# A change to a kernel

A Trainium2 kernel in raw Bass. Each change is traced through the code before it is run; then its result is given, and at the end why.

## The inputs

From the reference program:

~~~python
D_MODEL = 2048
BATCH = 1
SEQ = 256
DEPTH = 1
N_MEM = 256
BRANCH_W = 1024
N_BRANCH = 3
CHUNK = 128
SG_GROUPS = 8
SG_GROUP_W = BRANCH_W // SG_GROUPS
SSM_GROUP_W = 16
SSM_GROUPS = BRANCH_W // SSM_GROUP_W
SSM_STATE = 64
XA_HEADS = 4
XA_HEAD_DIM = BRANCH_W // XA_HEADS
N_IN = 7 * BRANCH_W + N_BRANCH * D_MODEL
EPS = 1e-6
DT_MIN = 1e-3
DT_MAX = 1e-1
EIG_CLIP = 1e-4
N_MIXERS = 2
GRID_W = 64
N_HEADS = 16
HEAD_DIM = D_MODEL // N_HEADS
WIN_H_MAX = 8
WIN_W = 16
CONV_WIDTH = 31
D_FF = 4 * D_MODEL
N_CONV_LAYERS = (DEPTH + N_MIXERS - 1) // N_MIXERS
N_NA_LAYERS = DEPTH // N_MIXERS
NORM_EPS = 1e-5
_drawn_inputs = setup_inputs
def setup_inputs(seed=0):
    out = dict(first_inputs(seed))
    for name, value in second_inputs(seed + 1).items():
        if name != "x":
            out[name + "_2"] = value
    return out
def setup_inputs(seed=0):
    import zlib
    import numpy as np
    out = dict(_drawn_inputs(seed))
    spreads = {}
    factors = {'mem_norm_g': 8.0,
     'sg_ln_g': 18.998,
     'sg_ln_b': 64.0,
     'ssm_a_re': 64.0,
     'ssm_a_im': 27.88,
     'ssm_log_dt': 28.112,
     'ssm_b_re': 38.296,
     'ssm_b_im': 38.296,
     'ssm_c_re': 37.992,
     'ssm_c_im': 38.536,
     'glu_w': 16.614,
     'glu_b': 64.0,
     'norm_mix_g_2': 6.061,
     'norm_ffn_g_2': 3.997,
     'final_norm_g_2': 7.809,
     'conv_b_pw1_2': 6.134,
     'conv_b_dw_2': 10.161,
     'conv_ln_g_2': 5.571,
     'conv_ln_b_2': 6.591,
     'conv_b_pw2_2': 4.078,
     'sg_b': 3.342}
    for name, (base, spread) in spreads.items():
        noise = np.random.default_rng([zlib.crc32(name.encode()), seed]).standard_normal(out[name].shape)
        drawn = base * np.exp(spread * noise) if base else spread * noise
        out[name] = __import__('jax').numpy.asarray(drawn.astype(out[name].dtype))
    for name, factor in factors.items():
        out[name] = (out[name] * factor).astype(out[name].dtype)
    return out
~~~

## The kernel

This version passes the check below. Parts that the changes do not touch are left out, as marked.

~~~python
import math
from contextlib import ExitStack
import numpy as np
import concourse.bass as bass
from concourse import mybir
F32 = mybir.dt.float32
F32R = mybir.dt.float32r
I32 = mybir.dt.int32
ALU = mybir.AluOpType
ACT = mybir.ActivationFunctionType
AX = mybir.AxisListType.X
T = 256
# ... lines 13 to 22 left out
NCONST = _n
class Job:
    def __init__(self, stage, t, kind, name, idx, nch):
# ... lines 26 to 31 stand in the diff
    held = [None] * 4
    b = 0
# ... lines 34 to 44 stand in the diff
                if j.stage not in ("p2", "dn"):
                    counts["half"] += 1
                    j.half = counts["half"]
            else:
                counts["evac"] += len(j.banks)
                j.evac = counts["evac"]
            jobs.append(j)
        for i in range(members[0].nch):
            for j in members:
                steps.append((j, i))
                j.end = len(steps)
# ... lines 56 to 108 left out
STEP, JOBS = plan()
NC = len(STEP)
ENDED = {j.end: j for j in JOBS}
AT = {(j.stage, j.t): j for j in JOBS}
def end(stage, t):
    return AT[stage, t].end
# ... lines 115 to 121 stand in the diff
    LOW_G[_c] = LOW_G.get(_c - 1, 0) + (_c in ON_POOL)
# ... lines 123 to 134 stand in the diff
    def wait_ge(self, sem, v):
        if self.seen.get(id(sem), 0) < v:
            self.e.wait_ge(sem, v)
            self.seen[id(sem)] = v
    def own(self):
        self.n += 1
        return 1
# ... lines 142 to 145 left out
def taps_plan():
    lanes, nxt, done, have, at, n_done = {}, 0, set(), 0, {}, 0
# ... lines 148 to 187 left out
def _build(nc, a, out, ctx):
    def sem(name):
        return ctx.enter_context(nc.semaphore(name))
    ctx.enter_context(nc.sbuf_tensor("arena", [128, 212800 // 4], F32))
    base = 16512
    def at(name, off, n, dt=F32):
        return nc.alloc_sbuf_tensor_at(name, [128, n], dt, offset=base + off)[:, :]
    K1 = 1024
# ... lines 196 to 198 left out
    o_YX = o_YA + 16 * K1
    o_YB = o_YX + 16 * K1
    o_X = o_YB + 16 * K1
# ... lines 202 to 209 left out
    def pair2(name, off):
        return at(name, off, 512).rearrange("p (r t) -> p r t", r=2)
    Hr = tiles("Hr", o_H, 32, F32R)
    Yr = tiles("Yr", o_YA, 48, F32R)
    Xf = tiles("Xf", o_X, 16)
    Mf = tiles("Mf", o_M, 16)
    cst = at("cst", o_C, NCONST)
    o = o_C + NCONST * 4
    ones = at("ones", o, 128)
    ident = at("ident", o + 512, 128)
    small = at("small", o + 1024, 64)
    o += 1024 + 256
    assert o + 6 * 1024 <= 212800, o
    scr = [at(f"scr{i}", o + i * 1024, T) for i in range(4)]
    Pb = [at(f"Pb{i}", o + (4 + i) * 1024, T) for i in range(2)]
    Vn = at("Vn", o_F, 2048).rearrange("p (m n) -> p m n", m=2)
    uT = tiles("uT", o_F + 8 * K1, 8)
    Bs = at("Bs", o_F + 16 * K1, 2048).rearrange("p (r t n) -> p r t n", r=2, t=8)
    Cs = at("Cs", o_F + 24 * K1, 2048).rearrange("p (r k n) -> p r k n", r=2, k=32)
    tab = at("tab", o_F + 32 * K1, 2048).rearrange("p (s w k n) -> p s w k n", s=2, w=2, k=32)
    sq0 = tiles("sq0", o_YB, 16)
# ... lines 231 to 243 stand in the diff
    KT = tiles("KT", o_X + 8 * K1, 8)
    vn = at("vn", o_M, 2048).rearrange("p (c n) -> p c n", c=2)
    zb = tiles("zb", o_M + 8 * K1, 8)
    pT = at("pT", o_YX, 512).rearrange("p (m t) -> p m t", m=2)
    F0 = tiles("F0", o_F, 16)
    upad = [at(f"upad{i}", o_F + 28 * K1 + i * 1152, 286) for i in range(4)]
    F1 = tiles("F1", o_H, 16)
    extra = [at(f"extra{i}", o_F + (33 + i) * K1, T) for i in range(2)]
    dg = [[at(f"dg{i}{h}", oo, 31 * 128, F32R).rearrange("p (j n) -> p j n", j=31) for h, oo in enumerate(both)]
          for i, both in enumerate(((o_YA, o_YA + 31 * 512), (o_YA + 62 * 512, o_F)))]
    ub = [[at(f"ub{i}{h}", o_F + 33 * K1 + (2 * i + h) * 1152, 286, F32R) for h in range(2)] for i in range(2)]
    w62 = [at(f"w62{i}", o_F + 38 * K1 + i * 256, 62, d) for i, d in enumerate((F32R, F32))]
    keep = [at(f"keep{i}", o_F + 16 * K1 + i * K1, T) for i in range(4)]
    scrB = [at(f"scrB{i}", o_F + 20 * K1 + i * K1, T) for i in range(8)]
    bank = [ctx.enter_context(nc.psum_tensor(f"bank{i}", [128, 512], F32))[:, :] for i in range(8)]
# ... lines 259 to 277 left out
        return cst[:, off:off + 1]
    def cvs(name):
# ... lines 280 to 285 stand in the diff
    s_cst0, s_cst, s_bc, s_sg, s_out = sem("s_cst0"), sem("s_cst"), sem("s_bc"), sem("s_sg"), sem("s_out")
    s_x = [sem(f"s_x{i}") for i in range(4)]
    s_mem = [sem(f"s_mem{i}") for i in range(4)]
    s_xa = [sem(f"s_xagain{i}") for i in range(4)]
    s_v, s_a, s_p = sem("s_v"), sem("s_a"), sem("s_p")
    s_hi, s_low_v, s_low_g, s_mm = sem("s_hi"), sem("s_low_v"), sem("s_low_g"), sem("s_mm")
    s_half, s_comb, s_evac = sem("s_half"), sem("s_comb"), sem("s_evac")
# ... lines 293 to 295 left out
    s_xn, s_hh, s_hl = sem("s_xn"), sem("s_hh"), sem("s_hl")
    s_mq, s_mn, s_mh, s_ml = sem("s_mq"), sem("s_mn"), sem("s_mh"), sem("s_ml")
    s_u = sem("s_u")
    s_ang, s_sin, s_s5 = sem("s_ang"), sem("s_sin"), sem("s_s5")
    s_tab, s_bu, s_m, s_n, s_n4, s_cy, s_s5y = (sem("s_tab"), sem("s_bu"), sem("s_m"), sem("s_n"), sem("s_n4"),
                                               sem("s_cy"), sem("s_s5y"))
# ... lines 302 to 310 left out
    s_sc, s_max, s_exp, s_soft, s_tr, s_pt, s_pv, s_o = (sem("s_sc"), sem("s_max"), sem("s_exp"), sem("s_soft"),
# ... lines 312 to 331 left out
    def sync(e):
# ... lines 333 to 347 left out
        for c in range(1, NC + 1):
            if c + RAW - 1 < NC:
                w.wait_ge(s_mm, c)
# ... lines 351 to 354 left out
            if c in (8, 12):
                e.dma_start(Bs[:, c // 4 - 2, :, :], a["BT"][:, c // 4 - 2, :, :]).then_inc(s_bc, 16)
            if c in (10, 14):
                e.dma_start(Cs[:, c // 4 - 2, :, :], a["CT"][:, c // 4 - 2, :, :]).then_inc(s_bc, 16)
# ... lines 359 to 370 left out
    def gpsimd(e):
        w = Waits(e)
        def low(c):
            if c not in ON_POOL:
                return
# ... lines 376 to 394 stand in the diff
            e.tensor_tensor(cs[:, 0, :], cs[:, 0, :], wpt[:, 1, :], ALU.subtract)
            e.tensor_tensor(cs[:, 1, :], cs[:, 1, :], wpt[:, 0, :], ALU.add).then_inc(s_tab, 1)
# ... lines 397 to 400 left out
        for c in range(1, NC):
# ... lines 402 to 407 left out
            if c == S5:
                tables(0)
            if S5 <= c < S5 + 31 * S5_STEP and (c - S5) % S5_STEP == 0:
                tables((c - S5) // S5_STEP + 1)
    def scalar(e):
        w = Waits(e)
        def high(c):
            w.wait_ge(s_raw[c % RAW], 16 * (c // RAW + 1))
            if c >= WN:
                w.wait_ge(s_mm, c - WN + 1)
# ... lines 418 to 421 left out
        def half(j, dst, **kw):
            w.wait_ge(s_mm, j.end)
            e.activation(dst, bank[j.banks[0]][:, T:2 * T], ACT.Copy, **kw).then_inc(s_half, 1)
# ... lines 425 to 430 left out
        def evac(j):
# ... lines 432 to 434 left out
            elif j.stage == "q":
                w.wait_ge(s_hl, 8)
                half(j, qT[:, t, :], scale=1.0 / 16)
            elif j.stage == "av":
                w.wait_ge(s_mm, j.end)
                w.wait_ge(s_ml, 8)
                for i in range(2):
# ... lines 442 to 448 stand in the diff
                w.wait_ge(s_z, 4)
                for i in range(2):
                    e.activation(Vn[:, i, t * 512:t * 512 + 512], bank[j.banks[i]], ACT.Copy).then_inc(s_evac, 1)
            elif j.stage == "au":
# ... lines 453 to 455 left out
            elif j.stage == "ag":
# ... lines 457 to 459 left out
                w.wait_ge(s_mm, end("v", 1))
                gated(j, t, ya)
            elif j.stage in ("g0", "g2", "g1"):
                if j.stage == "g0":
# ... lines 464 to 466 left out
                elif j.stage == "g2":
                    w.wait_ge(s_gl, 16)
                    if t >= 2:
                        w.wait_ge(s_mg, 16 + t - 1)
# ... lines 471 to 476 stand in the diff
            elif j.stage == "b0":
                w.wait_ge(s_gm, 8)
                half(j, Mf[:, t, :])
            elif j.stage == "b2":
# ... lines 481 to 484 left out
            elif j.stage == "xg":
# ... lines 486 to 491 left out
            elif j.stage == "glu":
# ... lines 493 to 498 left out
            elif j.stage == "bg":
                w.wait_ge(s_glu, 8)
# ... lines 501 to 507 stand in the diff
                if t >= 4:
                    w.wait_ge(s_mg, 32 + t - 3)
                half(j, kept(j))
            elif j.stage == "out":
# ... lines 512 to 518 stand in the diff
                half(j, kept(j))
            elif j.stage == "a":
                w.wait_ge(s_mm, j.end)
# ... lines 522 to 524 left out
                e.activation(kept(j), bank[j.banks[0]][:, 0:T], ACT.Identity, bias=cv("bpw1", t)).then_inc(s_evac, 1)
            elif j.stage == "gt":
                w.wait_ge(s_mm, j.end)
# ... lines 528 to 530 left out
                e.activation(kept(j), bank[j.banks[0]][:, 0:T], ACT.Tanh, scale=0.5,
                             bias=hb[:, t:t + 1]).then_inc(s_evac, 1)
# ... lines 533 to 544 left out
            elif j.stage == "up":
# ... lines 546 to 552 left out
                w.wait_ge(s_mm, FFN + 64 * q)
# ... lines 554 to 560 left out
                e.activation(scrB[t % 8], Xf[:, t - 48, :], ACT.Square).then_inc(s_oq, 1)
        def softmax(c):
            h, i = divmod(c - ATT, 12)
# ... lines 564 to 569 stand in the diff
                w.wait_ge(s_tr, n + 1)
                w.wait_ge(s_mm, end("v", 1))
                e.activation(pT[:, :, s * 128:s * 128 + 128], bank[7][:, 256:512].rearrange("p (m t) -> p m t", m=2),
                             ACT.Copy).then_inc(s_pt, 1)
            elif i >= 10:
                n = 2 * h + i - 10
                w.wait_ge(s_pv, n + 1)
                e.activation(qT[:, n, :], bank[7][:, 0:T], ACT.Copy).then_inc(s_o, 1)
        def norm_v(c):
# ... lines 579 to 589 left out
                                 ACT.Sqrt).then_inc(s_vroot, 1)
            elif c in (LN_V + 4, LN_V + 5):
                i = c - LN_V - 4
# ... lines 593 to 599 stand in the diff
                w.wait_ge(s_tr, 8)
                if t >= 2:
                    w.wait_ge(s_gy, t - 1)
# ... lines 603 to 606 left out
            elif i == 4:
                w.wait_ge(s_gy, t + 1)
                w.wait_ge(s_mm, end("b0", 15))
                e.activation(gp.hi[:, t, :], uT[:, t, :], ACT.Copy, scale=0.5).then_inc(s_gph, 1)
        def out_first(t):
            j = AT["out", t]
# ... lines 613 to 622 left out
        def post(c):
# ... lines 624 to 627 left out
            for t in range(16):
                w.wait_ge(s_mx, t + 1)
                w.wait_ge(s_mm, c)
# ... lines 631 to 645 left out
        def norm_conv():
            for i, bk in enumerate((6, 0)):
                w.wait_ge(s_cmm, i + 1)
                e.activation(Mf[:, 14 + i, :], bank[bk][:, 0:T], ACT.Identity, bias=cv("bdw", 14 + i)).then_inc(s_cpe, 1)
            e.preload_act_table(ACT.Sqrt)
            for n, (t0, nt) in enumerate(((0, 4), (4, 4), (8, 4), (14, 2), (12, 2))):
                w.wait_ge(s_ctr, n + 1)
                w.wait_ge(s_mm, P1_END)
                e.activation(F1[:, t0:t0 + nt, :], Mf[:, t0:t0 + nt, :], ACT.Square).then_inc(s_lsq, 1)
            w.wait_ge(s_lnm, 1)
            e.activation(m1, bank[7][:, 0:T], ACT.Copy).then_inc(s_m1, 1)
# ... lines 657 to 680 left out
        for c in range(1, NC + 1):
# ... lines 682 to 698 left out
            if MEM_N + 1 <= c < MEM_N + 9:
                u = 2 * (c - MEM_N - 1)
                w.wait_ge(s_mn, u // 2 + 1)
                w.wait_ge(s_mm, end("bx", 7))
                e.activation(mp.hi[:, u:u + 2, :], Mf[:, u:u + 2, :], ACT.Copy).then_inc(s_mh, 1)
            if c == S5_SIN:
# ... lines 705 to 708 left out
                e.activation(tab[:, :, 0, :, :], angt.rearrange("p (s k n) -> p s k n", s=2, k=32),
                             ACT.Sin).then_inc(s_sin, 1)
            if LN_V < c < Z:
# ... lines 712 to 718 stand in the diff
                w.wait_ge(s_mg, 32 + t + 1)
                w.wait_ge(s_mm, end("glu", 7))
                e.activation(mgp.hi[:, t, :], Mf[:, t, :], ACT.Copy, scale=0.5).then_inc(s_mgh, 1)
# ... lines 722 to 737 left out
            if c == PIVOT:
                w.wait_ge(s_piv, 1)
                e.activation(mA, bank[7][:, 0:T], ACT.Copy, scale=2.0).then_inc(s_mA, 1)
# ... lines 741 to 745 left out
    def vector(e):
        w = Waits(e)
        def low(c):
# ... lines 749 to 751 left out
            e.tensor_tensor(wl[:, c % RAW, :], raw[:, c % RAW, :], wh[:, c % WN, :].bitcast(F32),
                            ALU.subtract).then_inc(s_low_v, 1)
# ... lines 754 to 760 left out
        def rstd(n, dst, eps):
            w.wait_ge(s_mean, n)
            e.tensor_scalar(dst, bank[7][:, 0:T], eps, None, ALU.add).then_inc(s_eps, 1)
            w.wait_ge(s_root, n)
            e.reciprocal(dst, dst).then_inc(s_rstd, 1)
        def scaled(i, buf, gname, r, s_scaled, s_high, pair, s_low):
# ... lines 767 to 770 left out
            if i >= 2:
                u = 2 * i - 4
                w.wait_ge(s_high, i - 1)
                e.tensor_tensor(pair.lo[:, u:u + 2, :], buf[:, u:u + 2, :], pair.hi[:, u:u + 2, :].bitcast(F32),
                                ALU.subtract).then_inc(s_low, 1)
        def add_half(j, dst):
            w.wait_ge(s_half, j.half)
            e.tensor_tensor(dst, dst, bank[j.banks[0]][:, 0:T], ALU.add).then_inc(s_comb, 1)
        def gated(j, n, other, pair, scale=None):
# ... lines 780 to 784 left out
            if scale is None:
                e.tensor_tensor(pair.lo[:, j.t, :], s, pair.hi[:, j.t, :].bitcast(F32), ALU.subtract).then_inc(s_gl, 1)
            else:
                e.scalar_tensor_tensor(pair.lo[:, j.t, :], s, scale, pair.hi[:, j.t, :].bitcast(F32), ALU.mult,
                                       ALU.subtract).then_inc(s_gl, 1)
        def evac(j):
            t, bk = j.t, bank[j.banks[0]]
            if j.stage == "bx":
# ... lines 793 to 795 left out
                e.tensor_tensor(uT[:, t, :], uT[:, t, :], r_x, ALU.mult).then_inc(s_u, 1)
# ... lines 797 to 813 left out
            elif j.stage == "b0":
# ... lines 815 to 817 left out
                e.scalar_tensor_tensor(Mf[:, t, :], kept(AT["g0", t]), 1.0, Mf[:, t, :], ALU.add,
                                       ALU.mult).then_inc(s_mg, 1)
            elif j.stage in ("b2", "b1"):
                n = (16 if j.stage == "b2" else 32) + t + 1
                gate = kept(AT["g2" if j.stage == "b2" else "g1", t])
# ... lines 823 to 826 left out
                w.wait_ge(s_v, w.n)
                w.wait_ge(s_mg, n - 16)
                e.tensor_tensor(Mf[:, t, :], Mf[:, t, :], kept(j), ALU.add).then_inc(s_mg, 1)
            elif j.stage == "xg":
                add_half(j, kept(j))
                gated(j, 8 + t, qT[:, t, :], yx)
            elif j.stage == "glu":
                add_half(j, kept(j))
                w.wait_ge(s_comb, j.comb)
                e.tensor_scalar(kept(j), kept(j), cv("glub", t), 0.5, ALU.add, ALU.mult).then_inc(s_glb, 1)
# ... lines 837 to 845 left out
            elif j.stage == "gt":
                if t == 0:
                    e.tensor_scalar(hb, cvs("bpw1")[:, 16:32], 0.5, None, ALU.mult).then_inc(s_hb, 1)
                taps(("before", j.end))
                w.wait_ge(s_evac, j.evac)
# ... lines 851 to 857 left out
                if t >= 14:
                    w.wait_ge(s_uh, t - 13)
                    w.wait_ge(s_pad, t + 1)
                    e.tensor_tensor(ub[t - 14][1][:, 0:286], upad[t % 4], ub[t - 14][0][:, 0:286].bitcast(F32),
                                    ALU.subtract).then_inc(s_ul, 1)
            elif j.stage == "p2":
                w.wait_ge(s_mm, j.end)
# ... lines 865 to 870 left out
                e.scalar_tensor_tensor(h2.lo[:, t, :], Xf[:, t, :], cv("ffn", t), h2.hi[:, t, :].bitcast(F32), ALU.mult,
                                       ALU.subtract).then_inc(s_h2l, 1)
# ... lines 873 to 878 left out
            elif j.stage == "up":
# ... lines 880 to 888 left out
                e.tensor_tensor(hid.lo[:, t % 16, :], s, hid.hi[:, t % 16, :].bitcast(F32),
                                ALU.subtract).then_inc(s_hidl, 1)
            elif j.stage == "dn":
                x = Xf[:, t % 16, :]
                w.wait_ge(s_mm, j.end)
# ... lines 894 to 917 left out
        def vexp(dst, x, t1, t2):
# ... lines 919 to 934 left out
            for i, c in enumerate((1 / 720, 1 / 120, 1 / 24, 1 / 6, 0.5, 1.0)):
                w.wait_ge(s_v, w.n)
                e.scalar_tensor_tensor(dst, dst, c, x, ALU.add, ALU.mult).then_inc(s_v, w.own())
                if i == 0:
                    e.tensor_tensor(t1, t1, t2, ALU.subtract).then_inc(s_v, w.own())
# ... lines 940 to 947 left out
                w.wait_ge(s_v, w.n)
                e.tensor_tensor(dst, dst, x, ALU.mult).then_inc(s_v, w.own())
# ... lines 950 to 956 stand in the diff
            e.tensor_scalar(V(4), cvs("are"), -1e-4, None, ALU.min).then_inc(s_v, w.own())
            w.wait_ge(s_v, w.n)
            e.tensor_tensor(V(5), V(4), V(1), ALU.mult).then_inc(s_v, w.own())
            e.tensor_tensor(V(6), cvs("aim"), V(1), ALU.mult).then_inc(s_v, w.own())
            yield from vexp(V(7), V(5), V(2), V(3))
            yield from reduce_angle(V(6), V(2))
            w.wait_ge(s_v, w.n)
            e.tensor_scalar(V(8), V(6), 16.0, None, ALU.mult).then_inc(s_v, w.own())
            yield from reduce_angle(V(8), V(2))
            an = ang.rearrange("p (s k n) -> p s k n", s=2, k=32)
            io = cvs("iota")[:, None, :].broadcast_to((128, 32, 16))
            w.wait_ge(s_rstd, 2)
            w.wait_ge(s_v, w.n)
            e.tensor_tensor(an[:, 0, :, :], V(8)[:, :, None].broadcast_to((128, 32, 16)), io,
                            ALU.mult).then_inc(s_v, w.own())
            e.tensor_tensor(an[:, 1, :, :], V(6)[:, :, None].broadcast_to((128, 32, 16)), io,
# ... lines 973 to 980 left out
        def s5_scales():
            lbr, lbi, lr, li = V(9), V(10), V(4), cvs("aim")
            w.wait_ge(s_sin, 2)
            e.tensor_tensor(lbr, V(7), tab[:, 1, 0, :, 1], ALU.mult).then_inc(s_v, w.own())
            e.tensor_tensor(lbi, V(7), tab[:, 1, 1, :, 1], ALU.mult).then_inc(s_v, w.own())
            e.tensor_tensor(V(11), lr, lr, ALU.mult).then_inc(s_v, w.own())
            e.tensor_tensor(V(12), li, li, ALU.mult).then_inc(s_v, w.own())
            w.wait_ge(s_v, w.n)
            e.tensor_scalar(lbr, lbr, -1.0, None, ALU.add).then_inc(s_v, w.own())
            e.tensor_tensor(V(11), V(11), V(12), ALU.add).then_inc(s_v, w.own())
            w.wait_ge(s_v, w.n)
            e.reciprocal(V(11), V(11)).then_inc(s_v, w.own())
            yield
# ... lines 994 to 1003 stand in the diff
            yield
            cr = V(13)[:, :, None].broadcast_to((128, 32, 32))
            ci = V(15)[:, :, None].broadcast_to((128, 32, 32))
            w.wait_ge(s_bc, 64)
            w.wait_ge(s_v, w.n)
            e.tensor_tensor(ct[:, 0, :, :], Cs[:, 0, :, :], ci, ALU.mult).then_inc(s_v, w.own())
            yield
            w.wait_ge(s_v, w.n)
            e.tensor_tensor(Cs[:, 0, :, :], Cs[:, 0, :, :], cr, ALU.mult).then_inc(s_v, w.own())
            e.tensor_tensor(ct[:, 1, :, :], Cs[:, 1, :, :], ci, ALU.mult).then_inc(s_v, w.own())
            yield
            w.wait_ge(s_v, w.n)
            e.tensor_tensor(Cs[:, 1, :, :], Cs[:, 1, :, :], cr, ALU.mult).then_inc(s_v, w.own())
            yield
            e.tensor_tensor(Cs[:, 0, :, :], Cs[:, 0, :, :], ct[:, 1, :, :], ALU.subtract).then_inc(s_v, w.own())
            yield
            w.wait_ge(s_v, w.n)
            e.tensor_scalar(rr, V(7), 1.0, None, ALU.mult).then_inc(s_v, w.own())
# ... lines 1022 to 1043 stand in the diff
                w.wait_ge(s_v, w.n - 1)
                e.tensor_tensor_scan(wsc[:, 0, :], rb, wm1[:, 0, :], 0.0, ALU.mult, ALU.add).then_inc(s_v, w.own())
# ... lines 1046 to 1067 stand in the diff
                e.tensor_scalar(s, s, 0.044715, 1.0, ALU.mult, ALU.add).then_inc(s_v, w.own())
                w.wait_ge(s_v, w.n)
                w.wait_ge(s_s5y, t + 1)
# ... lines 1071 to 1074 left out
            elif i == 4:
                w.wait_ge(s_gph, t + 1)
                w.wait_ge(s_gy, t + 1)
                e.scalar_tensor_tensor(gp.lo[:, t, :], y, 0.5, gp.hi[:, t, :].bitcast(F32), ALU.mult,
                                       ALU.subtract).then_inc(s_gpl, 1)
        def norm_v(c):
            if c == LN_V:
                w.wait_ge(s_evac, AT["av", 1].evac)
# ... lines 1083 to 1109 left out
        def spatial(c):
            i, half_step = divmod(c - Z, 2)
            if half_step == 1:
# ... lines 1113 to 1115 left out
                for g in (2 * i, 2 * i + 1):
                    o = 256 * (g % 2)
                    ins = e.scalar_tensor_tensor(zb[:, g, :].rearrange("p (c t) -> p c t", c=2),
# ... lines 1119 to 1121 left out
                ins.then_inc(s_z, 1)
        def softmax(c):
# ... lines 1124 to 1126 left out
            if i < 10 and i % 5 == 1:
                w.wait_ge(s_sc, n + 1)
                e.reduce_max(mx, bank[7][:, 0:T], AX).then_inc(s_v, w.own())
# ... lines 1130 to 1160 left out
        def post(c):
# ... lines 1162 to 1174 left out
            def x1a(t0):
                f = F0[:, t0:t0 + 4, :]
                w.wait_ge(s_f0, 16)
                e.tensor_tensor(f, f, row(r).broadcast_to((128, 4, T)), ALU.mult).then_inc(s_v, w.own())
# ... lines 1179 to 1191 left out
            for t in range(17):
# ... lines 1193 to 1199 left out
                if t >= 1:
                    w.wait_ge(s_mx, t)
                    w.wait_ge(s_h1h, t)
                    e.tensor_tensor(h1.lo[:, t - 1, :], Mf[:, t - 1, :], h1.hi[:, t - 1, :].bitcast(F32),
                                    ALU.subtract).then_inc(s_h1l, 1)
# ... lines 1205 to 1225 left out
        def centre(t0, nt):
# ... lines 1227 to 1231 left out
            e.tensor_tensor(m, m, row(mA).broadcast_to((128, nt, T)), ALU.subtract).then_inc(s_ctr, 1)
        def norm_conv():
# ... lines 1234 to 1240 left out
            e.tensor_tensor(m, m, row(mA).broadcast_to((128, 2, T)), ALU.subtract).then_inc(s_ctr, 1)
# ... lines 1242 to 1246 left out
            def less(t0):
# ... lines 1248 to 1250 left out
                e.tensor_tensor(f, f, row(m1).broadcast_to((128, 4, T)), ALU.subtract).then_inc(s_v, w.own())
# ... lines 1252 to 1254 left out
            e.scalar_tensor_tensor(m2, bank[6][:, 0:T], 1e-5, m2, ALU.add, ALU.subtract).then_inc(s_lneps, 1)
            w.wait_ge(s_lnroot, 1)
            e.reciprocal(rs, m2).then_inc(s_v, w.own())
            for t0 in range(0, 18, 2):
                if t0 in (2, 6, 10):
                    less(t0 + 2)
                if t0 < 16:
                    f = Mf[:, t0:t0 + 2, :]
                    w.wait_ge(s_v, w.n)
                    e.tensor_tensor(f, f, row(rs).broadcast_to((128, 2, T)), ALU.mult).then_inc(s_lns, 1)
                if t0 >= 2:
                    w.wait_ge(s_cph, t0 // 2)
                    e.tensor_tensor(cp.lo[:, t0 - 2:t0, :], Mf[:, t0 - 2:t0, :], cp.hi[:, t0 - 2:t0, :].bitcast(F32),
                                    ALU.subtract).then_inc(s_cpl, 1)
        e.memset(ones, 1.0 / 2048).then_inc(s_ones, 1)
        for i in range(4):
            for t in range(4 * i, 4 * i + 4):
                w.wait_ge(s_x0h, t + 1)
                e.scalar_tensor_tensor(hp0.lo[:, t, :], Xf[:, t, :], cv("pre", t), hp0.hi[:, t, :].bitcast(F32),
                                       ALU.mult, ALU.subtract).then_inc(s_x0l, 1)
# ... lines 1275 to 1281 left out
        for c in range(1, NC + 1):
# ... lines 1283 to 1296 left out
            if MEM_N <= c < MEM_N + 10:
                w.wait_ge(s_rstd, 2)
                scaled(c - MEM_N, Mf, "memg", r_mem, s_mn, s_mh, mp, s_ml)
            if S5_SET <= c <= S5_SIN:
                next(main_setup, None)
                if c == S5_SIN:
                    for _ in main_setup:
                        pass
            if S5_SIN < c < S5:
# ... lines 1306 to 1311 left out
                spatial(c)
            if ATT <= c < ATT + 48:
# ... lines 1314 to 1322 stand in the diff
                w.wait_ge(s_mgh, t + 1)
                w.wait_ge(s_mg, 32 + t + 1)
                e.scalar_tensor_tensor(mgp.lo[:, t, :], Mf[:, t, :], 0.5, mgp.hi[:, t, :].bitcast(F32), ALU.mult,
                                       ALU.subtract).then_inc(s_mgl, 1)
# ... lines 1327 to 1343 left out
            if c == POST + 1:
                w.wait_ge(s_w62h, 1)
                e.tensor_tensor(w62[1], cst[:, C_OFF["wdw"][0] + 14 * 31:C_OFF["wdw"][0] + 16 * 31],
                                w62[0].bitcast(F32), ALU.subtract).then_inc(s_w62l, 1)
# ... lines 1348 to 1357 left out
        for i in range(4):
            for t in range(4 * i, 4 * i + 4):
                ins = e.scalar_tensor_tensor(Xf[:, t, :], Xf[:, t, :], cv("fin", t), keep[3], ALU.mult, ALU.mult)
            ins.then_inc(s_fin, 1)
    def tensor(e):
# ... lines 1363 to 1369 left out
        def chunk(c):
# ... lines 1371 to 1374 left out
            if i == 0:
                for before in j.before:
                    if before is not None and before.kind == "W":
                        w.wait_ge(s_comb, before.comb)
                    elif before is not None:
                        w.wait_ge(s_evac, before.evac)
# ... lines 1381 to 1388 left out
            if j.kind == "M":
                for kk in range(2):
# ... lines 1391 to 1394 left out
                    for h in range(2):
# ... lines 1396 to 1400 left out
                        ins = e.matmul(dst, xl, rh, start=False, stop=last_part and kk == 1)
            else:
                dst = bank[j.banks[0]]
                for kk in range(8):
# ... lines 1405 to 1408 left out
                    if j.kind == "W":
                        e.matmul(dst.rearrange("p (h t) -> p h t", h=2), lh, pair.both[:, :, k, :],
                                 start=first_part and kk == 0, stop=last_part and kk == 7, skip_group_check=True)
                        ins = e.matmul(dst[:, 0:T], ll, pair.hi[:, k, :], start=False, stop=last_part and kk == 7,
                                       skip_group_check=True)
                    else:
                        e.matmul(dst[:, 0:T], lh, pair.hi[:, k, :], start=first_part and kk == 0, stop=False)
                        e.matmul(dst[:, 0:T], lh, pair.lo[:, k, :], start=False, stop=False)
                        ins = e.matmul(dst[:, 0:T], ll, pair.hi[:, k, :], start=False, stop=last_part and kk == 7)
            ins.then_inc(s_mm, 1)
# ... lines 1419 to 1444 stand in the diff
            n, s = 2 * h + i // 5, i // 5
            if i < 10 and i % 5 == 0:
                w.wait_ge(s_comb, AT["k", 7].comb)
# ... lines 1448 to 1451 left out
                for d in range(2):
                    ins = e.matmul(bank[7][:, 0:T], qT[:, 2 * h + d, s * 128:s * 128 + 128], KT[:, 2 * h + d, :],
                                   start=d == 0, stop=d == 1)
                ins.then_inc(s_sc, 1)
            elif i < 10 and i % 5 == 4:
                w.wait_ge(s_soft, n + 1)
                w.wait_ge(s_id, 1)
                for m in range(2):
                    ins = e.transpose(bank[7][:, 256 + m * 128:256 + m * 128 + 128], Pb[s][:, m * 128:m * 128 + 128],
                                      ident)
                ins.then_inc(s_tr, 1)
            elif i >= 10:
                n = 2 * h + i - 10
                w.wait_ge(s_evac, AT["v", 1].evac)
                w.wait_ge(s_pt, 2 * h + 2)
                w.wait_ge(s_o, n)
                for m in range(2):
                    ins = e.matmul(bank[7][:, 0:T], Vn[:, m, n * 128:n * 128 + 128], pT[:, m, :], start=m == 0,
                                   stop=m == 1)
                ins.then_inc(s_pv, 1)
        def conv_last():
            for i, bk in enumerate((6, 0)):
# ... lines 1474 to 1476 left out
                w.wait_ge(s_evac, AT["gt", 15].evac)
                for j in range(31):
# ... lines 1479 to 1482 left out
                    ins = e.matmul(bank[bk][:, 0:T], dl, uh, start=False, stop=j == 30)
                ins.then_inc(s_cmm, 1)
        def sum_of(bk, src, ts, first_part=False, last_part=False):
            for t in ts:
                ins = e.matmul(bank[bk][:, 0:T], ones, src[:, t, :], start=first_part and t == ts[0],
# ... lines 1488 to 1505 left out
        for c in range(NC):
# ... lines 1507 to 1513 left out
            if c in (BIAS + 1, BIAS + 3):
# ... lines 1515 to 1519 left out
                e.matmul(bank[7], ones, sgw[:, 4 * h:4 * h + 4, :], start=True, stop=True).then_inc(s_wsum, 1)
            if Z <= c < Z + 8 and (c - Z) % 2 == 0:
# ... lines 1522 to 1526 left out
                for g in (2 * i, 2 * i + 1):
                    for h in range(2):
                        o = 256 * (g % 2) + 128 * h
                        ins = e.matmul(bank[7][:, o:o + 128], vn[:, h, g * 128:g * 128 + 128], sgw[:, g, :], start=True,
                                       stop=True)
                ins.then_inc(s_zmm, 1)
# ... lines 1533 to 1545 stand in the diff
                w.wait_ge(s_sum, 3)
                w.wait_ge(s_eps, 3)
                mean(extra[1])
# ... lines 1549 to 1641 left out
~~~

## The check

Each version is built for the chip and then run in the instruction-level simulator with its race detector on. The run must end, and the outputs must be finite and agree with the reference within bounds. A version can fail by a data race, a semaphore race, a deadlock, NaN or inf, wrong values, a read of memory that it has not written, or a refusal by the build. The simulator fills memory that was never written with NaN and refuses most reads of bytes that still belong to an earlier tile.

## Change 1, to the kernel above

~~~diff
--- before.py
+++ after.py
@@ -26,6 +26,7 @@
         self.stage, self.t, self.kind, self.name, self.idx, self.nch = stage, t, kind, name, idx, nch
         self.banks, self.before = [], []
         self.end = self.half = self.comb = self.evac = 0
+NEAR_S5 = ("au", "ag", "g0", "b0", "xg", "g2", "b2", "g1", "glu")
 def plan():
     steps, jobs = [], []
     counts = {"half": 0, "comb": 0, "evac": 0}
@@ -34,11 +35,12 @@
     def group(*members):
         nonlocal b
         for j in members:
+            nb = 3 if j.stage in NEAR_S5 else 4
             for _ in range(2 if j.kind == "M" else 1):
-                j.banks.append(b % 4)
-                j.before.append(held[b % 4])
-                held[b % 4] = j
-                b += 1
+                j.banks.append(b % nb)
+                j.before.append(held[b % nb])
+                held[b % nb] = j
+                b = b % nb + 1
             if j.kind == "W":
                 counts["comb"] += 1
                 j.comb = counts["comb"]
@@ -115,7 +117,7 @@
 def first(stage, t=0):
     return next(c for c in range(NC) if STEP[c][0] is AT[stage, t])
 P1, P1_END = first("a"), end("gt", 15)
-ON_POOL = {c for c in range(4, 46, 2)} | set(range(P1, P1_END + 4))
+ON_POOL = {c for c in range(4, 32, 2)} | set(range(P1, P1_END + 4))
 LOW_V, LOW_G = {}, {}
 for _c in range(NC):
     LOW_V[_c] = LOW_V.get(_c - 1, 0) + (_c not in ON_POOL)
@@ -123,12 +125,13 @@
 RX = 5
 MEM_SQ, MEM_R = 17, 23
 MEM_N = 26
-S5_SET, S5_SIN, S5_STEP = 16, 33, 5
+S5_SET, S5_SIN, S5_STEP = 50, 67, 5
 BIAS = 36
-S5 = 45
+S5 = 81
+Q_ORDER = (3, 0, 1, 2)
 LN_V, Z = 48, 55
 ATT = 112
-GELU = 168
+GELU, GELU_STEP = 168, 11
 class Waits:
     def __init__(self, e):
         self.e, self.seen, self.n = e, {}, 0
@@ -231,13 +234,15 @@
     ang = at("ang", o_YB, 1024)
     angt = at("angt", o_YB + 4 * K1, 1024)
     ct = at("ct", o_YB + 8 * K1, 2048).rearrange("p (r k n) -> p r k n", r=2, k=32)
-    sv = at("sv", o_X + 8 * K1, 40 * 32).rearrange("p (i n) -> p i n", n=32)
+    sv = at("sv", o + 4 * K1, 512).rearrange("p (i n) -> p i n", n=32)
     wcs = [pair2(f"wcs{i}", o_YB + 2 * i * K1) for i in range(2)]
     wsc = pair2("wsc", o_YB + 4 * K1)
     wpt = pair2("wpt", o_YB + 6 * K1)
     wm1 = pair2("wm1", o_YB + 8 * K1)
     wm2 = pair2("wm2", o_YB + 10 * K1)
     wn = [pair2(f"wn{i}", o_YB + (12 + 2 * i) * K1) for i in range(2)]
+    wn_early = [pair2(f"wnE{i}", o_YX + (8 + 2 * i) * K1) for i in range(2)]
+    wn_late = [pair2(f"wnL{i}", o_X + (12 + 2 * i) * K1) for i in range(2)]
     sgw = at("sgw", o_F, 1024).rearrange("p (g t) -> p g t", g=8)
     sgb = at("sgb", o_F + 4 * K1, 1024).rearrange("p (g t) -> p g t", g=8)
     qT = tiles("qT", o_X, 8)
@@ -280,6 +285,9 @@
         off, width = C_OFF[name]
         return cst[:, off:off + width]
     rr = cvs("ldt")
+    def states(tt, q):
+        return wn[q] if q < 2 else (wn_early if tt < 3 else wn_late)[q - 2]
+    S5_BANK = (3, 4, 5, 6)
     def row(ap):
         return ap.rearrange("p (o t) -> p o t", o=1)
     s_raw = [sem(f"s_raw{i}") for i in range(RAW)]
@@ -376,19 +384,20 @@
             w.wait_ge(s_hi, c + 1)
             e.tensor_tensor(wl[:, c % RAW, :], raw[:, c % RAW, :], wh[:, c % WN, :].bitcast(F32),
                             ALU.subtract).then_inc(s_low_g, 1)
-        def tables(k):
-            cs = wcs[k % 2]
+        def tables(n):
+            k = n // 4 * 4 + Q_ORDER[n % 4]
+            cs = wcs[n % 2]
             d, p = (x.rearrange("p r (a b) -> p r a b", a=16) for x in (cs, wpt))
             def sides(r, j):
                 return (tab[:, 0, r, k, :][:, :, None].broadcast_to((128, 16, 16)),
                         tab[:, 1, j, k, :][:, None, :].broadcast_to((128, 16, 16)))
             w.wait_ge(s_s5, 1)
-            if k >= 2:
-                w.wait_ge(s_n, k - 1)
+            if n >= 2:
+                w.wait_ge(s_n, n - 1)
             e.tensor_tensor(d[:, 0, :, :], *sides(0, 0), ALU.mult)
             e.tensor_tensor(d[:, 1, :, :], *sides(1, 0), ALU.mult).then_inc(s_p, w.own())
-            if k >= 1:
-                w.wait_ge(s_tab, k)
+            if n >= 1:
+                w.wait_ge(s_tab, n)
             e.tensor_tensor(p[:, 0, :, :], *sides(0, 1), ALU.mult)
             e.tensor_tensor(p[:, 1, :, :], *sides(1, 1), ALU.mult).then_inc(s_p, w.own())
             w.wait_ge(s_p, w.n)
@@ -442,7 +451,6 @@
                     e.activation(vn[:, i, t * 512:t * 512 + 512], bank[j.banks[i]], ACT.Copy,
                                  accum_out=sums[:, i, t:t + 1]).then_inc(s_evac, 1)
             elif j.stage == "k":
-                w.wait_ge(s_s5, 1)
                 half(j, KT[:, t, :])
             elif j.stage == "v":
                 w.wait_ge(s_mm, j.end)
@@ -471,6 +479,8 @@
                 else:
                     w.wait_ge(s_gm, 16)
                     w.wait_ge(s_o, 8)
+                    if t >= 12:
+                        w.wait_ge(s_cy, 8)
                 half(j, kept(j))
                 w.wait_ge(s_comb, j.comb)
                 e.activation(kept(j), kept(j), ACT.Tanh, scale=0.5).then_inc(s_gate, 1)
@@ -501,7 +511,7 @@
                 if t >= 4:
                     w.wait_ge(s_gl, 16 + t - 3)
                 half(j, kept(j))
-                w.wait_ge(s_cy, 16)
+                w.wait_ge(s_cy, 8)
                 gated(j, 16 + t, yb, scale=0.25)
             elif j.stage == "b1":
                 w.wait_ge(s_gl, 24)
@@ -512,7 +522,7 @@
                 if t == 0:
                     e.preload_act_table(ACT.Sqrt)
                 w.wait_ge(s_gm, 24)
-                w.wait_ge(s_cy, 16)
+                w.wait_ge(s_cy, 8)
                 w.wait_ge(s_o, 8)
                 if t >= 2:
                     w.wait_ge(s_f0, t - 1)
@@ -564,6 +574,7 @@
             n, s = 2 * h + i // 5, i // 5
             if i < 10 and i % 5 == 1:
                 w.wait_ge(s_max, n + 1)
+                w.wait_ge(s_s5, 1)
                 e.activation(Pb[s], bank[7][:, 0:T], ACT.Exp, bias=stat[:, 4 * s:4 * s + 1],
                              accum_out=stat[:, 4 * s + 1:4 * s + 2]).then_inc(s_exp, 1)
             elif i < 10 and i % 5 == 4:
@@ -593,7 +604,7 @@
                 w.wait_ge(s_vrstd, 2)
                 e.activation(vn[:, i, :], vn[:, i, :], ACT.Copy, scale=stat[:, 4 * i + 2:4 * i + 3]).then_inc(s_vn, 1)
         def gelu(c):
-            t, i = divmod(c - GELU, 6)
+            t, i = divmod(c - GELU, GELU_STEP)
             s = Pb[t % 2]
             if i == 0:
                 w.wait_ge(s_s5y, t + 1)
@@ -712,7 +723,7 @@
                 norm_v(c)
             if ATT <= c < ATT + 48:
                 softmax(c)
-            if GELU <= c < GELU + 48:
+            if GELU <= c < GELU + 8 * GELU_STEP:
                 gelu(c)
             if c - 1 in ENDED and ENDED[c - 1].stage == "b1":
                 t = ENDED[c - 1].t
@@ -950,7 +961,8 @@
             yield
         V = lambda i: sv[:, i, :]
         def s5_setup():
-            w.wait_ge(s_hl, 8)
+            w.wait_ge(s_u, 8)
+            w.wait_ge(s_mn, 8)
             e.tensor_scalar(V(0), cvs("ldt"), 1.0, None, ALU.mult).then_inc(s_v, w.own())
             yield from vexp(V(1), V(0), V(2), V(3))
             w.wait_ge(s_v, w.n)
@@ -994,10 +1006,10 @@
             e.tensor_tensor(V(13), lbr, lr, ALU.mult).then_inc(s_v, w.own())
             e.tensor_tensor(V(14), lbi, li, ALU.mult).then_inc(s_v, w.own())
             e.tensor_tensor(V(15), lbi, lr, ALU.mult).then_inc(s_v, w.own())
-            e.tensor_tensor(V(16), lbr, li, ALU.mult).then_inc(s_v, w.own())
+            e.tensor_tensor(V(0), lbr, li, ALU.mult).then_inc(s_v, w.own())
             w.wait_ge(s_v, w.n)
             e.tensor_tensor(V(13), V(13), V(14), ALU.add).then_inc(s_v, w.own())
-            e.tensor_tensor(V(15), V(15), V(16), ALU.subtract).then_inc(s_v, w.own())
+            e.tensor_tensor(V(15), V(15), V(0), ALU.subtract).then_inc(s_v, w.own())
             w.wait_ge(s_v, w.n)
             e.tensor_tensor(V(13), V(13), V(11), ALU.mult).then_inc(s_v, w.own())
             e.tensor_tensor(V(15), V(15), V(11), ALU.mult).then_inc(s_v, w.own())
@@ -1022,22 +1034,21 @@
             e.scalar_tensor_tensor(Cs[:, 1, :, :], Cs[:, 1, :, :], -1.0, ct[:, 0, :, :], ALU.mult,
                                    ALU.subtract).then_inc(s_s5, 1)
         def s5_main(c):
-            k, i = divmod(c - S5, S5_STEP)
-            tt, bv = k // 4, bank[4 + k % 2].rearrange("p (r t) -> p r t", r=2)
-            cb = wcs[k % 2][:, 0:1, :].broadcast_to((128, 2, T))
-            sb = wcs[k % 2][:, 1:2, :].broadcast_to((128, 2, T))
+            n, i = divmod(c - S5, S5_STEP)
+            tt, q = n // 4, Q_ORDER[n % 4]
+            k, bv = 4 * tt + q, bank[S5_BANK[q]].rearrange("p (r t) -> p r t", r=2)
+            cb = wcs[n % 2][:, 0:1, :].broadcast_to((128, 2, T))
+            sb = wcs[n % 2][:, 1:2, :].broadcast_to((128, 2, T))
             if i == 1:
-                w.wait_ge(s_bu, k // 2 + 1)
-                w.wait_ge(s_tab, k + 1)
+                w.wait_ge(s_bu, tt + 1)
+                w.wait_ge(s_tab, n + 1)
                 w.wait_ge(s_s5, 1)
-                if k >= 1:
-                    w.wait_ge(s_n4, k)
+                if n >= 1:
+                    w.wait_ge(s_n4, n)
                 e.tensor_tensor(wm1, bv, cb, ALU.mult).then_inc(s_v, w.own())
                 e.tensor_tensor(wm2, bv, sb, ALU.mult).then_inc(s_m, 1)
             elif i == 2:
-                if k >= 4 and k % 4 == 0:
-                    s5_out(k // 4 - 1)
-                w.wait_ge(s_m, k + 1)
+                w.wait_ge(s_m, n + 1)
                 e.tensor_tensor(wm1[:, 0, :], wm1[:, 0, :], wm2[:, 1, :], ALU.add).then_inc(s_v, w.own())
                 e.tensor_tensor(wm1[:, 1, :], wm1[:, 1, :], wm2[:, 0, :], ALU.subtract).then_inc(s_v, w.own())
                 rb = rr[:, k:k + 1].broadcast_to((128, T))
@@ -1046,22 +1057,27 @@
                 w.wait_ge(s_v, w.n - 1)
                 e.tensor_tensor_scan(wsc[:, 1, :], rb, wm1[:, 1, :], 0.0, ALU.mult, ALU.add).then_inc(s_v, w.own())
             elif i == 3:
+                if n >= 4 and n % 4 == 0:
+                    s5_out(tt - 1)
                 w.wait_ge(s_v, w.n)
                 e.tensor_tensor(wm1, wsc, cb, ALU.mult).then_inc(s_v, w.own())
                 e.tensor_tensor(wm2, wsc, sb, ALU.mult).then_inc(s_n, 1)
             elif i == 4:
-                w.wait_ge(s_n, k + 1)
-                if k >= 2:
-                    w.wait_ge(s_cy, k // 2)
-                n = wn[k % 2]
-                e.tensor_tensor(n[:, 0, :], wm1[:, 0, :], wm2[:, 1, :], ALU.subtract).then_inc(s_v, w.own())
-                e.tensor_tensor(n[:, 1, :], wm1[:, 1, :], wm2[:, 0, :], ALU.add).then_inc(s_n4, 1)
+                w.wait_ge(s_n, n + 1)
+                w.wait_ge(s_cy, tt)
+                if tt >= 3:
+                    w.wait_ge(s_sc, 8)
+                else:
+                    w.wait_ge(s_mm, end("v", 1))
+                st = states(tt, q)
+                e.tensor_tensor(st[:, 0, :], wm1[:, 0, :], wm2[:, 1, :], ALU.subtract).then_inc(s_v, w.own())
+                e.tensor_tensor(st[:, 1, :], wm1[:, 1, :], wm2[:, 0, :], ALU.add).then_inc(s_n4, 1)
         def s5_out(t):
-            w.wait_ge(s_cy, 2 * t + 2)
+            w.wait_ge(s_cy, t + 1)
             e.scalar_tensor_tensor(uT[:, t, :], uT[:, t, :], cv("d", t), bank[6][:, 0:T], ALU.mult,
                                    ALU.add).then_inc(s_s5y, 1)
         def gelu(c):
-            t, i = divmod(c - GELU, 6)
+            t, i = divmod(c - GELU, GELU_STEP)
             s, y = Pb[t % 2], uT[:, t, :]
             if i == 1:
                 w.wait_ge(s_gq, t + 1)
@@ -1314,9 +1330,9 @@
                 softmax(c)
             if S5 <= c < S5 + 32 * S5_STEP:
                 s5_main(c)
-            if c == S5 + 32 * S5_STEP + 2:
+            if c == S5 + 32 * S5_STEP + 3:
                 s5_out(7)
-            if GELU <= c < GELU + 48:
+            if GELU <= c < GELU + 8 * GELU_STEP:
                 gelu(c)
             if c - 1 in ENDED and ENDED[c - 1].stage == "b1":
                 t = ENDED[c - 1].t
@@ -1419,26 +1435,25 @@
         def mean(src):
             w.wait_ge(s_ones, 1)
             e.matmul(bank[7][:, 0:T], ones, src, start=True, stop=True).then_inc(s_mean, 1)
-        def bu(k):
-            tt = k // 4
+        def bu(tt):
             w.wait_ge(s_u, tt + 1)
             w.wait_ge(s_bc, 64)
-            w.wait_ge(s_m, k)
+            w.wait_ge(s_evac, AT["v", 1].evac)
+            w.wait_ge(s_m, 4 * tt)
+            w.wait_ge(s_s5y, tt - 1)
             for r in range(2):
-                for q in (k % 4, k % 4 + 1):
-                    ins = e.matmul(bank[4 + q % 2][:, r * T:(r + 1) * T], Bs[32 * q:32 * q + 32, r, tt, :],
+                for q in range(4):
+                    ins = e.matmul(bank[S5_BANK[q]][:, r * T:(r + 1) * T], Bs[32 * q:32 * q + 32, r, tt, :],
                                    uT[32 * q:32 * q + 32, tt, :], start=True, stop=True)
             ins.then_inc(s_bu, 1)
-        def cy(k):
-            w.wait_ge(s_n4, k + 2)
+        def cy(tt):
+            w.wait_ge(s_n4, 4 * tt + 4)
             w.wait_ge(s_s5, 1)
-            if k >= 4 and k % 4 == 0:
-                w.wait_ge(s_s5y, k // 4)
+            w.wait_ge(s_m, min(4 * tt + 5, 32))
             for r in range(2):
-                for i in range(2):
-                    q = k % 4 + i
-                    ins = e.matmul(bank[6][32 * q:32 * q + 32, 0:T], Cs[:, r, k + i, :], wn[i][:, r, :], start=r == 0,
-                                   stop=r == 1)
+                for q in range(4):
+                    ins = e.matmul(bank[6][32 * q:32 * q + 32, 0:T], Cs[:, r, 4 * tt + q, :], states(tt, q)[:, r, :],
+                                   start=r == 0, stop=r == 1)
             ins.then_inc(s_cy, 1)
         def softmax(c):
             h, i = divmod(c - ATT, 12)
@@ -1533,13 +1548,13 @@
             if ATT <= c < ATT + 48:
                 softmax(c)
             if S5 <= c < S5 + 32 * S5_STEP:
-                k, i = divmod(c - S5, S5_STEP)
-                if i == 0 and k % 2 == 0:
-                    bu(k)
-                if i == 2 and k % 2 == 0 and k >= 2:
-                    cy(k - 2)
+                n, i = divmod(c - S5, S5_STEP)
+                if i == 0 and n % 4 == 0:
+                    bu(n // 4)
+                if i == 2 and n % 4 == 0 and n >= 4:
+                    cy(n // 4 - 1)
             if c == S5 + 32 * S5_STEP + 2:
-                cy(30)
+                cy(7)
             if c == POST:
                 w.wait_ge(s_psum, 16)
                 mean(keep[0])
~~~

### Trace

1. The diff, hunk by hunk.
 - `NEAR_S5`, `group`: nine stages rotate over banks 0-2 and the others over 0-3; `b` becomes `b % nb + 1`.
 - `ON_POOL`: even chunks 4 to 30 instead of 4 to 44.
 - Constants: `S5_SET, S5_SIN` = 50, 67; `S5` = 81; `Q_ORDER`; `GELU_STEP` = 11. `ATT` stays 112.
 - `sv`: 512 floats over the bytes of `Pb`; new `wn_early` (in `o_YX`) and `wn_late` (in `o_X`).
 - `states`, `S5_BANK` = banks 3, 4, 5, 6.
 - `tables`: order index `n`, tile index `k`.
 - Scalar: the `k` stage loses its `s_s5` wait, `Exp` gains it; the `s_cy` thresholds go from 16 to 8.
 - `s5_setup`: waits on `s_u` and `s_mn`; in `s5_scales` `V(16)` becomes `V(0)`.
 - `s5_main`, `s5_out`: `n` order, four state buffers, new waits on `s_cy`, `s_sc`, `s_mm`.
 - `gelu`: stride 11 on scalar and vector.
 - `bu`, `cy`: one call for each `tt`, four quadrants.

2. Bank rotation. Is an index out of range after a change of `nb`? With nb = 4, `b` becomes 1 to 4 and `b % 4` stays in 0-3; a following nb = 3 job takes `b % 3` in 0-2. `held[b % nb]` and `banks` use the same index, so the wait in `chunk` still names the last job on that bank. Closed.

3. `sv`. 512 floats / 32 gives slots 0 to 15, or 2 KiB, exactly the two `Pb` tiles. Does a printed slot exceed 15? `V(16)` became `V(0)`, whose last printed reader is `vexp(V(1), V(0), ...)` in the setup, long before. The highest printed slot is 15. The total does not grow, since the bytes lie inside `Pb`.

4. Does `Pb` collide with `sv`? The first softmax writer in the printed lines is `Exp` at c = 113, behind `w.wait_ge(s_s5, 1)`. `rr` receives `V(7)` before `s_s5` is raised. The setup starts behind `s_u` 8 and `s_mn` 8, which cover the multiplies by `r_x` and `r_mem`. Where those two rows live is left out. No fault in the printed part.

5. Tables on the Pool queue, by hand. n = 0: k = 3, buffer 0. n = 1: k = 0, buffer 1. n = 2: waits `s_n` ≥ 1, so the readers of buffer 0 are finished (`wm2 = wsc*sb` carries the increment, and the `cb` reader comes just before it on the same queue). n = 31: k = 28 + 2 = 30. `tables((c - S5) // S5_STEP + 1)` reaches 31. The vector waits `s_tab` ≥ n + 1. Consistent.

6. PSUM. Bank 6 holds both `bu` for q = 3 and the output of `cy`. With `Q_ORDER` starting at 3, n = 4 reads bank 6 first. `bu(1)` at c = 101 writes bank 6 behind `s_m` ≥ 4, and `cy(0)` at c = 103 waits `s_m` ≥ min(5, 32) = 5, which is the n = 4 pair of products. The vector issues those at c = 102 and needs only `s_bu` 2, `s_tab` 5, `s_n4` 4, so nothing circular arises. `s5_out(0)` at n = 4, i = 3 (c = 104) waits `s_cy` 1. `bu(2)` at c = 121 waits `s_s5y` ≥ 1. Closed; the last `cy(7)` waits `s_m` 32 and `s_n4` 32, both reachable.

7. State buffers. `wn_early` covers bytes 8-12 KiB of `o_YX`; its writes wait `s_mm` for the end of `v` 1. `wn_late` starts at `o_X + 12 K1`; `KT` starts at `o_X + 8 K1` with 8 tiles of 1 KiB, so `wn_late` is `KT[4..7]`, the keys of heads 2 and 3. The guard is `if tt >= 3: w.wait_ge(s_sc, 8)`, meaning all eight scores are over. The bytes are protected. Can the wait be met at that point of the vector's queue?

8. Position of the first such wait. tt = 3 begins at n = 12; the branch is i = 4, so c = 81 + 12*5 + 4 = 145. The wait stands before both writes and applies to every q.

9. Position of the eighth `s_sc`. On TensorE `h, i = divmod(c - ATT, 12)`; a score is issued at i = 0 and i = 5. Head 2 spans c = 136 to 147 and gives increments 5 (c = 136) and 6 (c = 141). Head 3 begins at c = 148: increment 7 at c = 148, increment 8 at c = 153. So the vector at 145 asks for an event that TensorE issues at 153. Queues run separately, so TensorE may go ahead; does it need the vector on the way?

10. TensorE between 145 and 153. At c = 152 (h = 3, i = 4, n = 6) it executes `w.wait_ge(s_soft, n + 1)`, that is `s_soft` ≥ 7, before the score at c = 153. The seventh softmax needs `Exp` of n = 6 on scalar, which waits `s_max` ≥ 7. The maximum of n = 6 comes from `e.reduce_max(mx, bank[7][:, 0:T], AX)` on the vector under `i % 5 == 1`, at h = 3, i = 1, c = 149. The Trainium skill's PSUM page states that the VectorE queue is strict FIFO, so an instruction of c = 149 cannot pass a wait of c = 145.

11. Could the wait already be satisfied or skipped? `Waits.seen` for `s_sc` holds 6 from the n = 5 maximum (c = 142), below 8, so the wait is really emitted. Could the loop put the later softmax step earlier? The vector's loop calls `softmax(c)` and then `s5_main(c)` with the same `c`, and c = 149 is four trips later. Lines 1124-1126, which set `n` and `i`, are left out, but the scalar and tensor sides print the same division by 12, and the vector's `s_sc, n + 1` wait must match it. Could another engine raise the seventh `s_max`? It depends on `mx`, which only that vector step produces from this PSUM bank in the printed lines.

12. The cycle: the vector (c = 145) waits `s_sc` 8; TensorE (c = 152) waits `s_soft` 7; the softmax waits the scalar's `Exp`; `Exp` waits `s_max` 7; `s_max` 7 lies behind the vector's wait. No timing changes it.

13. Remaining places. `gelu` with stride 11: t = 0 at c = 168; `s5_out(0)` is at 104, and t = 7 at 168 + 77 = 245 needs `s5_out(7)` at c = 81 + 160 + 3 = 244. The order holds. `s_cy` thresholds of 8 match eight `cy` calls. The `t >= 12` wait on `s_cy` guards a stage some of whose other lines are left out.

14. Weighing. The riskiest data hazards, bank 6 and `sv` over `Pb`, are ordered by printed waits. The `s_sc` wait forms a circle on every schedule, about halfway through the run and before any output is complete. The forecast is a hang.

Verdict before the run: it deadlocks (chance of passing: 4 in 100).

### Result

The version deadlocked.

~~~text
DeadlockException: Deadlock detected!
simulate(): machine quiescent with 32 timeline(s) still parked — deadlock:
  core 0 I-13531: parked on SemWait { wait: SyncWait { sync_type: semaphore, id: 199, ant_name: Some("s_o"), wait_mode: sem_ge_imm, wait_value: Some(6), wait_reg: None }, receive_overhead_ns: 29 }
  core 0 I-1685: parked on SemWait { wait: SyncWait { sync_type: semaphore, id: 158, ant_name: Some("s_n"), wait_mode: sem_ge_imm, wait_value: Some(14), wait_reg: None }, receive_overhead_ns: 35 }
[cut]
~~~

## Trying a fix

Step 12 found it. `s_n` 14 is the Pool's `tables(15)`, needing n = 13 behind the vector's stop; `s_o` 6 is likely TensorE's left-out score guard at c = 148. Moving `ATT` puts the eighth score before c = 145 and keeps `KT` protected and the S5 schedule intact.

~~~diff
--- before.py
+++ after.py
@@ -131,5 +131,5 @@
 Q_ORDER = (3, 0, 1, 2)
 LN_V, Z = 48, 55
-ATT = 112
+ATT = 100
 GELU, GELU_STEP = 168, 11
 class Waits:
~~~

The eighth score moves to c = 141, before the vector's wait at 145, and its softmax inputs come from c at most 140. `bu(0)` already orders the end of `v` before c = 81, and S5 setup precedes `Exp` at 101. The last `s_pv` moves to c = 147, still after `cy(2)` at 143. Left-out scratch uses, or a later hidden fault in gates or reloads around `wn_late`, remain the main risk. Chance of passing: 73 in 100.

The patched version passed the check.

The run confirms that moving `ATT` to 100 breaks the circle and that the version then passes; it was not run on a chip. The patch cures the fault: the eighth score now comes at c = 141, ahead of the vector's wait at c = 145, and no wait is added or loosened. It gives up the old place of the softmax, c = 112 to 159. The reading of `s_o` 6 guessed at left-out lines, as it said.

## Why change 1 failed

The rule is the code's own order plus the Trainium skill's PSUM page, which calls VectorE's queue strict FIFO: a wait holds back every later instruction of its queue, so what it waits for may not depend on one of them. A chip would hang as well. The kernel before change 1 had no such wait, because its states stayed in the two `wn` buffers in `o_YB`, outside `KT`.

The trace in hindsight. The forecast was right. Steps 8 to 10 decided it: the wait at c = 145 against `reduce_max` at c = 149. The printed messages do not show the vector's own wait on `s_sc`; the missing `s_n` 14, from n = 13, i = 3 (c = 149), fits a stop at c = 145.

Step 12's "TensorE (c = 152) waits `s_soft` 7" is likely false as a picture of where it parked. The message shows `s_o` 6; the printed TensorE wait of that value, at n = 6, i = 10, is c = 158, past the blocked c = 152, so TensorE likely stopped sooner, in left-out lines. The dependency at c = 152 stands.

Step 14's "about halfway through the run" was a guess, since `NC` is not printed. Step 11 rested on left-out lines 1124-1126, step 4 on rows left out. The failing run could not test the hazards closed in step 6 to the end. The patched version ran to the end and passed with them in place, though with the softmax 12 chunks earlier.

To carry over. When a new wait guards a reused buffer, place it and every step that leads to its increment on the queues' chunk numbers; on a strict-FIFO queue such as VectorE's, the wait must not precede an instruction of the same queue on which that increment depends.
